# A change to a kernel

A Trainium2 kernel in raw Bass. Each change is traced through the code before it is run; then its result is given, and at the end why.

## The inputs

From the reference program:

~~~python
D_MODEL = 1024
BATCH = 1
SEQ = 256
DEPTH = 1
D_MIX = D_MODEL
ATTN_HEAD_DIM = 64
ATTN_HEADS = (D_MIX // 2) // ATTN_HEAD_DIM
ATTN_KV_HEADS = 2
ATTN_WIDTH = ATTN_HEADS * ATTN_HEAD_DIM
ATTN_KV_WIDTH = ATTN_KV_HEADS * ATTN_HEAD_DIM
WINDOW = 128
BLOCK = 128
ROPE_THETA = 10000.0
GLA_HEADS = 4
GLA_WIDTH = D_MIX - ATTN_WIDTH
GLA_DV = GLA_WIDTH // GLA_HEADS
GLA_DK = GLA_DV // 2
GLA_QK_WIDTH = GLA_HEADS * GLA_DK
GLA_GATE_RANK = 16
GLA_GATE_TAU = 16.0
GLA_CHUNK = 64
D_FF = 2816
PLE_DIM = 256
EPS = 1e-6
IN_SIZES = (ATTN_WIDTH, ATTN_KV_WIDTH, ATTN_KV_WIDTH,
            GLA_QK_WIDTH, GLA_QK_WIDTH, GLA_WIDTH, GLA_GATE_RANK, GLA_WIDTH)
D_IN = sum(IN_SIZES)
DEPTH_2 = 2
N_AB_LAYERS = (DEPTH_2 + 1) // 2
N_C_LAYERS = DEPTH_2 // 2
M_HEADS = 4
M_QK_DIM = 64
M_V_DIM = 128
M_CHUNK = 64
GATE_SOFTCAP = 15.0
G_HEADS = 4
G_K_DIM = 128
G_V_DIM = 128
G_CHUNK = 64
SHORT_CONV = 4
C_HEADS = 8
C_K_DIM = D_MODEL // C_HEADS
C_V_DIM = D_MODEL // C_HEADS
C_CHUNK = 32
def setup_inputs(seed=0):
    out = dict(first_inputs(seed))
    for name, value in second_inputs(seed + 1).items():
        if name != "x":
            out[name + "_2"] = value
    return out
def setup_inputs(seed=0):
    import zlib
    import numpy as np
    out = dict(_drawn_inputs(seed))
    spreads = {}
    factors = {'q_norm': 6.104,
     'k_norm': 5.215,
     'attn_sinks': 31.34,
     'ple_gate_norm': 3.801,
     'ffn_conv_b_2': 2.739}
    for name, (base, spread) in spreads.items():
        noise = np.random.default_rng([zlib.crc32(name.encode()), seed]).standard_normal(out[name].shape)
        drawn = base * np.exp(spread * noise) if base else spread * noise
        out[name] = __import__('jax').numpy.asarray(drawn.astype(out[name].dtype))
    for name, factor in factors.items():
        out[name] = (out[name] * factor).astype(out[name].dtype)
    return out
~~~

## The kernel

This version passes the check below. Parts that the changes do not touch are left out, as marked.

~~~python
from contextlib import ExitStack
import numpy as np
import concourse.bass as bass
from concourse import mybir
F32 = mybir.dt.float32
F32R = mybir.dt.float32r
U32 = mybir.dt.uint32
ALU = mybir.AluOpType
ACT = mybir.ActivationFunctionType
AX_X = mybir.AxisListType.X
P = 128
SEQ = 256
NT = SEQ // P
D = 1024
KC = D // P
F = 2816
FC = F // P
GROUP = 256
GROUPS = F // GROUP
BANK = 512
# ... lines 21 to 25 left out
PARTS = [("ffn0", 3 * GROUPS), ("mix0", 10), ("mix0o", 4), ("ffn1", 3 * GROUPS), ("emb", 1), ("ple", 4),
         ("ab", 15), ("abo", 4), ("ffn2", 3 * GROUPS), ("hg", 16), ("hgo", 4), ("ffn3", 3 * GROUPS)]
# ... lines 28 to 30 left out
def shape_constants():
# ... lines 32 to 39 left out
    ang = (np.arange(SEQ, dtype=np.float32)[:, None] * freq[None, :]).reshape(NT, P, 32)
# ... lines 41 to 49 left out
class Steps:
    def __init__(self, nc, ctx, numbered):
        self.nc, self.ctx, self.numbered = nc, ctx, numbered
        self.sems, self.count, self.made = {}, {}, {}
# ... lines 54 to 57 left out
    def did(self, engine, name):
        assert name not in self.made, name
        self.count[engine] = self.count.get(engine, 0) + 1
        self.made[name] = (f"{engine}_done", self.count[engine])
# ... lines 62 to 67 left out
def build(nc, A, out, numbered, stop=None):
    const_at, _ = shape_constants()
    ctx = ExitStack()
    with ctx:
        steps = Steps(nc, ctx, numbered)
        after = steps.after
        def sb(name, shape, dt=F32):
            return ctx.enter_context(nc.sbuf_tensor(name, shape, dt))
        def sem(name):
            return ctx.enter_context(nc.semaphore(name))
# ... lines 78 to 80 left out
        xh = sb("xh", [P, KC, SEQ], F32R)
        xl = sb("xl", [P, KC, SEQ], F32R)
        hidh = sb("hidh", [P, 2, 2, SEQ], F32R)
        hidl = sb("hidl", [P, 2, 2, SEQ], F32R)
# ... lines 85 to 90 left out
        psum = ctx.enter_context(nc.psum_tensor("psum", [P, 8, BANK], F32))
# ... lines 92 to 100 left out
        def bank(b, a=0, n=BANK):
            return psum[:, b, a:a + n]
# ... lines 103 to 107 left out
        cg = arena[:, 2048:4096].rearrange("p (a g c t) -> p a g c t", a=2, g=2, c=2)
# ... lines 109 to 111 left out
        taps = sb("taps", [P, 2, 4, 2 * FC])
# ... lines 113 to 120 left out
        conv_mid = sem("conv_mid")
        conv_one = sem("conv_one")
        conv_all = sem("conv_all")
# ... lines 124 to 183 left out
        def sp_ffn(sp, n):
# ... lines 185 to 191 left out
            s += 3 * (GROUPS - 3)
            for m in (0, 1):
                sp_gate_up(sp, s + 2 * m, 0, n, GROUPS - 2 + m)
            for m in range(3):
                sp_down(sp, s + 4 + m, 0, n, GROUPS - 3 + m)
        def ffn_loop(eng, body):
            body(0)
            with eng.Fori(1, GROUPS // 2 - 1) as i:
# ... lines 200 to 218 left out
        def three(pe_out, sh, sl, mh, ml, start, stop):
            nc.tensor.matmul(pe_out, sh, mh, start=start, stop=False, skip_group_check=True)
            nc.tensor.matmul(pe_out, sh, ml, start=False, stop=False, skip_group_check=True)
            return nc.tensor.matmul(pe_out, sl, mh, start=False, stop=stop, skip_group_check=True)
# ... lines 223 to 239 left out
        def act_rstds(act, name, r, total, count):
            nc.scalar.activation(r, total, ACT.Ln, scale=1.0 / count, bias=eps_col).then_inc(*steps.did("act", f"{name}.log"))
            act.wait_ge(*after(f"{name}.log"))
            nc.scalar.activation(r, r, ACT.Exp, scale=-0.5).then_inc(*steps.did("act", name))
        def pool_rstd(pool, name, total, n, count, scratch):
            nc.gpsimd.tensor_scalar(scratch, total, 1.0 / count, EPS, ALU.mult, ALU.add)\
# ... lines 246 to 269 left out
        def act_squares(act, src, total, t, b, done):
            nc.scalar.activation(cut(nrm, t, b), src, ACT.Square, scale=float(D) ** -0.5, accum_out=total[:, 2 * t + b:2 * t + b + 1])\
                .then_inc(*steps.did("act", done))
# ... lines 273 to 497 left out
                    pe_idle_products(pe, 6, 4)
                piece(0, 1)
                pe.wait_ge(*after(f"{X}.xl01"))
                piece(0, 2)
            first, second = IDLE_BANK.get(X, (4, 4))
            pe_idle_products(pe, IDLE_TURN.get(X, 0), first)
            pe_turn_second(pe, X)
            pe_idle_products(pe, IDLE_TURNED.get(X, 0), second)
            if piece:
                piece(0, 3)
                for k in range(4):
                    if k % 2 == 0:
                        wait_turned(pe, X, k // 2)
                    piece(1, k)
        def wait_turned(pe, X, b):
            pe.wait_ge(*after(f"{X}.xl1{b}"))
        def pe_piece(pe, p, hi, lo, start, i=0, tile=None):
            pe.wait_ge(lo_done, p + 1 + 2 * RING * i)
            wh, wl = weights(p, 1, D)
            for t, b in BANKS:
                if tile in (None, t):
                    tok, col = slice(t * P, t * P + P), slice(b * BANK, b * BANK + BANK)
                    last = three(bank(2 * t + b), hi[:, tok], lo[:, tok], wh[:, 0, col], wl[:, 0, col], start=start, stop=False)
            if tile != 0:
                last.then_inc(used, 1)
        def pe_last_pieces(pe, X, p, parts, split=(), ready={}):
            following = dict(steps_of).get(X)
            early = EARLY_TURN.get(X) if following else None
            rest = [n for n in range(len(parts)) if n not in split]
            order = [(0, b, n) for b in range(2) for n in split]
            order += [(0, b, n) for b in range(2) for n in rest]
            order += [(1, b, n) for b in range(2) for n in range(len(parts))]
            waited = set()
            for t, b, n in order:
                if n not in waited:
                    waited.add(n)
                    if n in ready:
                        pe.wait_ge(*ready[n])
                    pe.wait_ge(lo_done, p + n + 1)
                if (t, b, n) == (1, 1, early):
                    pe_turn_first(pe, following)
                hi, lo = parts[n]
                tok, col = slice(t * P, t * P + P), slice(b * BANK, b * BANK + BANK)
                wh, wl = weights(p + n, 1, D)
                last = three(bank(2 * t + b), hi[:, tok], lo[:, tok], wh[:, 0, col], wl[:, 0, col],
                             start=False, stop=(n == len(parts) - 1))
                if (t, b) == (1, 1):
                    last.then_inc(used, 1)
                elif n == len(parts) - 1:
                    last.then_inc(*steps.did("pe", f"{X}.acc{t}{b}"))
        def pe_out(pe, part, k, tile=None):
            if k == 0 and tile is None:
                wait_turned(pe, part, 0)
            pe_piece(pe, 2 * first_slot[part] + k, xh[:, k, :], xl[:, k, :], k == 0, tile=tile)
        def pe_out_last(pe, part):
            wait_turned(pe, part, 1)
            first = 4
            for k in range(4, first):
                pe_out(pe, part, k)
            pe_last_pieces(pe, part, 2 * first_slot[part] + first, [(xh[:, k, :], xl[:, k, :]) for k in range(first, 8)])
        def pe_unit(pe, p, rows=(), columns=(), shape=(4, 512), which=(0, 1, 2, 3), tile=None):
            for k in which:
                pe.wait_ge(lo_done, p + k + 1)
                wh, wl = weights(p + k, shape[0] // 2, shape[1])
                for kk in range(2):
                    kc = 2 * k + kk
                    for c0, c1, outs, starts in rows:
                        for t in range(NT) if tile is None else (tile,):
                            tok = slice(t * P, t * P + P)
                            last = three(outs[t], xh[:, kc, tok], xl[:, kc, tok], wh[:, kk, c0:c1], wl[:, kk, c0:c1],
                                         start=(kc == 0 and starts[t]), stop=(kc == KC - 1))
                    for c0, o, starts in columns:
                        c1 = c0 + o.shape[0]
                        last = three(o, wh[:, kk, c0:c1], wl[:, kk, c0:c1], xh[:, kc, :], xl[:, kc, :],
                                     start=(kc == 0 and starts), stop=(kc == KC - 1))
                if tile != 0:
                    last.then_inc(used, 1)
        def out_splits(split, eng, part, which):
            for k in which:
                split(eng, 2 * first_slot[part] + k, (2, D))
        def splits(split, eng, p, shape=(4, 512), which=(0, 1, 2, 3)):
            for k in which:
                split(eng, p + k, shape)
        def pe_gate_up(pe, n, g, q, p, i):
            if not isinstance(g, int) or n * GROUPS + g >= 2:
                pe.wait_ge(hid_lo, g + n * GROUPS - 1)
            for k in range(4):
                if isinstance(g, int) and g == 0 and k % 2 == 0:
                    wait_turned(pe, f"ffn{n}", k // 2)
                pe.wait_ge(lo_done, p + k + 1 + 2 * RING * i)
                wh, wl = weights(p + k, 2, 512)
                for kk in range(2):
                    kc = 2 * k + kk
                    for c in range(2):
                        for j in range(2):
                            col = slice(256 * j + 128 * c, 256 * j + 128 * c + 128)
                            last = three(psum[:, 4 + 2 * q + c, 256 * j:256 * j + 256], wh[:, kk, col],
                                         wl[:, kk, col], xh[:, kc, :], xl[:, kc, :],
                                         start=(kc == 0 and j == 0), stop=(kc == KC - 1))
                last.then_inc(used, 1)
        def pe_down(pe, n, g, q, p, i):
            pe.wait_ge(hid_lo, g + n * GROUPS + 1)
            for c in range(2):
                pe_piece(pe, p + c, hidh[:, q, c, :], hidl[:, q, c, :], False, i)
        def pe_ffn(pe, n):
            X = f"ffn{n}"
            p = 2 * first_slot[X]
            pe_between(pe, X)
            pe_gate_up(pe, n, 0, 0, p, 0)
            for b in range(4):
                nc.tensor.matmul(bank(b), zero_r[:, :], xh[:, 0:2, :], start=True, stop=True, skip_group_check=True)
            def body(i):
                for half in range(2):
                    q = p + 4 + 6 * half
                    pe_gate_up(pe, n, i * 2 + half + 1, (half + 1) % 2, q, i)
                    pe_down(pe, n, i * 2 + half, half, q + 4, i)
            ffn_loop(pe, body)
            b = tail_at(p)
            for m in range(2):
                pe_gate_up(pe, n, GROUPS - 2 + m, 1 - m, b + 4 * m, 0)
            pe_down(pe, n, GROUPS - 3, 0, b + 8, 0)
            pe.wait_ge(hid_lo, n * GROUPS + GROUPS - 1)
            if n == 1:
                pe_turn_p(pe)
            pe_last_pieces(pe, X, b + 10, [(hidh[:, q, c, :], hidl[:, q, c, :]) for q in (1, 0) for c in range(2)],
                           split=(0, 1), ready={2: (hid_lo, n * GROUPS + GROUPS)})
        def tail_at(p):
            return p + 4 + 6 * (GROUPS - 3)
        def act_hidden(act, n, g, q, p, i):
            G0 = n * GROUPS
            first = isinstance(g, int) and g == 0
            act.wait_ge(used, p + 2 * RING * i - (0 if first else 2))
            if n < 2:
                nc.scalar.activation(sg[:, q], psum[:, 4 + 2 * q:6 + 2 * q, 0:256], ACT.Silu).then_inc(sg_ready, 1)
                return
            for j in range(2):
                for c in range(2):
# ... lines 635 to 642 stand in the diff
        def dve_hidden(dve, n, g, q, i):
            G0 = n * GROUPS
            if n < 2:
                dve.wait_ge(sg_ready, g + G0 + 1)
# ... lines 647 to 665 stand in the diff
            if not (isinstance(g, int) and g < 2):
                act.wait_ge(used, p - 6 + 2 * RING * i)
            nc.scalar.activation(hidh[:, q], hp[:, q], ACT.Copy).then_inc(hid_hi, 1)
        def dve_hid_lo(dve, n, g, q):
            dve.wait_ge(hid_hi, g + n * GROUPS + 1)
            nc.vector.tensor_tensor(hidl[:, q], hp[:, q], hidh[:, q].bitcast(F32), ALU.subtract).then_inc(hid_lo, 1)
        def act_ffn(act, n, following):
            p = 2 * first_slot[f"ffn{n}"]
            def body(i):
                for half in range(2):
                    q, g = p + 4 + 6 * half, i * 2 + half
                    early = 4 if isinstance(g, int) and g == 0 else 2
                    for k in range(early):
                        split_hi(act, q + k, i=i)
                    act_hidden(act, n, g, half, q, i)
                    for k in range(early, 4):
                        split_hi(act, q + k, i=i)
                    act_hid_hi(act, n, g, half, q, i)
                    for k in range(4, 6):
                        split_hi(act, q + k, shape=(2, D), i=i)
            ffn_loop(act, body)
            b, g = tail_at(p), GROUPS - 1
            tail_splits = lambda *which: [split_hi(act, b + k) for k in which]
            tail_splits(0, 1)
            act_hidden(act, n, g - 2, 0, b, 0)
            tail_splits(2, 3)
            act_hid_hi(act, n, g - 2, 0, b, 0)
            tail_splits(4, 5, 6, 7)
            act_hidden(act, n, g - 1, 1, b + 6, 0)
            act_hid_hi(act, n, g - 1, 1, b + 6, 0)
            tail_splits(8, 9, 10, 11, 12)
            act_hidden(act, n, g, 0, b + 10, 0)
            tail_splits(13)
            act_hid_hi(act, n, g, 0, b + 16, 0)
            first_pieces(split_hi, act, following, (0, 1))
            if n == 1:
                act_turn_p(act)
        def dve_ffn(dve, n, following):
            p = 2 * first_slot[f"ffn{n}"]
            def body(i):
                for half in range(2):
                    q, g = p + 4 + 6 * half, i * 2 + half
                    early = 4 if isinstance(g, int) and g == 0 else 2
                    for k in range(early):
                        split_lo(dve, q + k, i=i)
                    dve_hidden(dve, n, g, half, i)
                    for k in range(early, 4):
                        split_lo(dve, q + k, i=i)
                    dve_hid_lo(dve, n, g, half)
                    for k in range(4, 6):
                        split_lo(dve, q + k, shape=(2, D), i=i)
            ffn_loop(dve, body)
            b, g = tail_at(p), GROUPS - 1
            tail_splits = lambda *which: [split_lo(dve, b + k) for k in which]
            tail_splits(0, 1)
            dve_hidden(dve, n, g - 2, 0, 0)
            tail_splits(2, 3)
            dve_hid_lo(dve, n, g - 2, 0)
            tail_splits(4, 5, 6, 7)
            dve_hidden(dve, n, g - 1, 1, 0)
            dve_hid_lo(dve, n, g - 1, 1)
            tail_splits(8, 9, 10, 11, 12)
            dve_hidden(dve, n, g, 0, 0)
            tail_splits(13)
            dve_hid_lo(dve, n, g, 0)
            first_pieces(split_lo, dve, following, (0, 1))
            if n == 1:
                dve_turn_p(dve)
        def rows(a):
            return a.rearrange("p (b n) -> p b n", b=2)
        def more_pieces(split, eng, st):
            if st in ("ple", "ab"):
                first_pieces(split, eng, st, (4, 5))
        def first_pieces(split, eng, st, which):
            for k in which if st in stages else ():
                if st in ("ple", "ab"):
                    first, shape = (2 * first_slot["emb"], (2, D)) if st == "ple" else (2 * first_slot["ab"], (8, 16))
                    split(eng, first + k, shape if k < 2 else (4, 512) if st == "ab" else (2, D))
                else:
                    split(eng, 2 * first_slot[st] + k)
# ... lines 746 to 793 left out
        def pe_a_proj(pe):
# ... lines 795 to 801 left out
            pe_unit(pe, piece_at(X, 2), columns=[(0, bank(5, 0, 256), True), (128, bank(5, 256, 256), False),
                                                 (256, psum[0:16, 6, 0:256], True)], shape=(4, 272))
        def act_a_rows(act):
            act.wait_ge(used, piece_at("mix0", 2))
            sq = sqa.rearrange("p (t n) -> p t n", t=NT)
            nc.scalar.activation(sq[:, :, 0:512], psum[:, 0:2, :], ACT.Square).then_inc(*steps.did("act", "a.sq"))
            nc.scalar.activation(sq[:, :, 512:640], psum[:, 2:4, 0:128], ACT.Square).then_inc(*steps.did("act", "a.sk"))
            nc.scalar.activation(av, psum[:, 2:4, 128:256], ACT.Copy).then_inc(*steps.did("act", "a.v"))
# ... lines 810 to 818 left out
        def dve_a_rows(dve):
# ... lines 820 to 822 left out
            nc.vector.tensor_tensor(kn.rearrange("p (t k d) -> p t k d", t=2, k=2),
                                    psum[:, 2:4, 0:128].rearrange("p t (k d) -> p t k d", k=2),
                                    r[:, :, 8:10].unsqueeze(3).broadcast_to([P, 2, 2, 64]), ALU.mult)\
                .then_inc(*steps.did("dve", "a.kn"))
            nc.vector.tensor_tensor(qn.rearrange("p (t k d) -> p t k d", t=2, k=8),
                                    psum[:, 0:2, :].rearrange("p t (k d) -> p t k d", k=8),
# ... lines 829 to 870 left out
        def act_a_turned(act):
            act.wait_ge(*after("a.T"))
            nc.scalar.activation(rows(qT), psum[:, 0:2, :], ACT.Copy).then_inc(*steps.did("act", "a.qT"))
# ... lines 874 to 984 left out
        def dve_g_k(dve):
            dve.wait_ge(used, piece_at("mix0", 3))
            nc.vector.tensor_copy(gk, bank(5)).then_inc(*steps.did("dve", "g.k"))
            nc.vector.tensor_copy(glrT, psum[0:16, 6, 0:256]).then_inc(*steps.did("dve", "g.rT"))
# ... lines 989 to 1088 left out
        def dve_g_put(dve, s):
# ... lines 1090 to 1092 left out
            if n == 0:
                nc.vector.tensor_copy(g_cross, psum[:, b:b + 2, 0:256]).then_inc(*steps.did("dve", "g.put0"))
# ... lines 1095 to 1097 left out
            at, new = g_at.rearrange("p q n -> p (q n)"), psum[:, b:b + 2, :].rearrange("p q n -> p (q n)")
# ... lines 1099 to 1152 left out
        def act_g_square(act):
            act.wait_ge(*after("g.O"))
            nc.scalar.activation(osq.rearrange("p (t n) -> p t n", t=NT), psum[:, 4:6, :], ACT.Square)\
                .then_inc(*steps.did("act", "g.osq"))
        def dve_g_out(dve):
# ... lines 1158 to 1161 left out
            nc.vector.tensor_tensor(sil, psum[:, 4:6, :], sil, ALU.mult).then_inc(*steps.did("dve", "g.og"))
# ... lines 1163 to 1283 left out
        def pe_ple(pe):
            pe.wait_ge(*after("emb.xl"))
            p = 2 * first_slot["emb"]
            for c in range(2):
                pe.wait_ge(lo_done, p + c + 1)
                wh, wl = weights(p + c, 1, D)
                for t, b in BANKS:
                    tok, col = slice(t * P, t * P + P), slice(b * BANK, b * BANK + BANK)
                    last = three(bank(4 + 2 * t + b), xh[:, 4 + c, tok], xl[:, 4 + c, tok], wh[:, 0, col], wl[:, 0, col],
# ... lines 1293 to 1296 left out
        def made(t):
            return psum[:, 4 + 2 * t:6 + 2 * t, :]
# ... lines 1299 to 1362 left out
        def dve_conv_rest(dve, name):
            b = conv_banks(name)
            for k in (2, 1, 0):
                dve.wait_ge(*after(f"{name}.c{k + 1}"))
                lag = 3 - k
                for c in range(4):
                    y = Y[name][:, c * 256 + lag:c * 256 + 256]
                    last = nc.vector.scalar_tensor_tensor(y, bank(b[c // 2], (c % 2) * 256, 256 - lag), conv_tap(name, k, c), y,
# ... lines 1371 to 1375 left out
        def pe_ab_first(pe):
            def piece(t, k):
                if k == (0 if t else 2):
                    if t == 1:
                        wait_turned(pe, "ab", 1)
                    for m in range(2):
                        pe.wait_ge(lo_done, ab_p["small"] + m + 1)
                        wh, wl = weights(ab_p["small"] + m, 4, 16)
                        for kk in range(4):
                            kc = 4 * m + kk
                            tok = slice(t * P, t * P + P)
                            last = three(bank(7, t * 16, 16), xh[:, kc, tok], xl[:, kc, tok], wh[:, kk, :], wl[:, kk, :],
                                         start=(kc == 0 and t == 0), stop=(kc == KC - 1))
# ... lines 1389 to 1429 left out
        def pe_gate_sums(pe):
# ... lines 1431 to 1446 left out
            pe.wait_ge(*after("gate.col"))
# ... lines 1448 to 1452 left out
        def dve_gate_rows(dve):
            dve.wait_ge(*after("gate.col"))
            dve.wait_ge(*after("gate.rowm"))
            c, x4 = by_t(gcum), mE.rearrange("p (k n) -> p k n", k=4)
            r4 = psum[:, 4:6, :].rearrange("p b (k n) -> p (b k) n", k=2)
# ... lines 1458 to 1461 left out
        def dve_delta_exponents(dve):
# ... lines 1463 to 1465 left out
            nc.vector.tensor_tensor(heads4(dE0), psum[:, 6:8, :].rearrange("p t (k d) -> p t k d", k=4),
# ... lines 1467 to 1489 left out
        def dve_m_v(dve):
            dve.wait_ge(used, ab_p["mv"] + 4)
            dve.wait_ge(*after("gate.ei"))
            nc.vector.tensor_tensor(heads4(mvE), psum[:, 0:2, :].rearrange("p t (k d) -> p t k d", k=4), spread_heads(gei), ALU.mult)\
# ... lines 1494 to 1527 left out
        def dve_m_out(dve):
# ... lines 1529 to 1536 left out
            nc.vector.tensor_tensor(m4, psum[:, 2:4, :].rearrange("p t (k d) -> p t k d", k=4), spread_heads(m_den), ALU.mult)\
# ... lines 1538 to 1556 left out
        def act_row_squares(act, name, sq):
            act.wait_ge(*after(f"{name}.R"))
            b = ROW_BANKS[name]
            nc.scalar.activation(by_t(sq), psum[:, b:b + 2, :], ACT.Square).then_inc(*steps.did("act", f"{name}.sq"))
# ... lines 1561 to 1563 left out
        def dve_row_scale(dve, name, dst, r, ready, done):
# ... lines 1565 to 1567 left out
            nc.vector.tensor_tensor(heads4(dst), psum[:, b:b + 2, :].rearrange("p t (k d) -> p t k d", k=4), spread_heads(r), ALU.mult)\
                .then_inc(*steps.did("dve", done))
        def pool_delta(pool):
            for name, ss, count, r in (("m", m_ss, P, m_r), ("dk", k_ss, 1, k_r), ("dq", q_ss, 1, q_r)):
                pool.wait_ge(*after(f"{name}.ss"))
                pool_rstd(pool, f"{name}.rr", ss, 8, count, r)
# ... lines 1574 to 1577 left out
            for name, a, at, done in (("m.sig", arena[:, 9216:10240], 0, "m.sigg"), ("d.gate", gtmp, 512, "ab.last")):
                pool.wait_ge(*after(name))
                nc.gpsimd.tensor_tensor(by_t(a), by_t(a), g[:, at:at + 512].unsqueeze(1).broadcast_to([P, NT, 512]), ALU.mult)\
                    .then_inc(*steps.did("pool", done))
# ... lines 1582 to 1603 left out
        def dve_delta_matrices(dve):
            dve.wait_ge(*after("dE"))
            def decayed(name, b, dst):
                dve.wait_ge(*after(f"{name}.p"))
                nc.vector.tensor_tensor(by_t(dst), psum[:, b:b + 2, :], by_t(dE), ALU.mult).then_inc(*steps.did("dve", name))
# ... lines 1609 to 1629 left out
        def act_delta_start(act):
            for name, dst, b in (("dN", dN, 0), ("dX", dX, 4)):
                act.wait_ge(*after(f"{name}.T"))
                nc.scalar.activation(by_t(dst), psum[:, b:b + 2, :], ACT.Copy).then_inc(*steps.did("act", name))
# ... lines 1634 to 1779 left out
        def act_ab(act):
# ... lines 1781 to 1812 left out
            nc.scalar.activation(by_t(arena[:, 9216:10240]), psum[:, 6:8, :], ACT.Sigmoid).then_inc(*steps.did("act", "m.sig"))
            S("dg", (2,))
            for name, dst, b in (("kT2", kT2, 4), ("kbT", kbT, 6), ("qT2", qT2, 2)):
                act.wait_ge(*after(f"{name}.T"))
                nc.scalar.activation(rows(dst), psum[:, b:b + 2, :], ACT.Copy).then_inc(*steps.did("act", name))
# ... lines 1818 to 1822 left out
            nc.scalar.activation(by_t(gtmp), psum[:, 6:8, :], ACT.Silu).then_inc(*steps.did("act", "d.gate"))
# ... lines 1824 to 1833 left out
        def dve_ab(dve):
# ... lines 1835 to 1842 left out
            nc.vector.tensor_copy(gcum, bank(7, 0, 16)).then_inc(*steps.did("dve", "gate.col"))
# ... lines 1844 to 1895 left out
        HW = 4 * SEQ
# ... lines 1897 to 1905 left out
        wide2 = lambda b: psum[:, b:b + 2, :].rearrange("p b n -> p (b n)")
# ... lines 1907 to 1929 left out
        def act_h_forget(act, u):
# ... lines 1931 to 1938 left out
            for x in range(4):
                t = slice(x * SEQ, x * SEQ + SEQ)
                col = slice(4 * u + x, 4 * u + x + 1)
                nc.scalar.activation(hb[u][:, t], hb[u][:, t], ACT.Ln, scale=rest[:, col], bias=lb[:, col])\
                    .then_inc(*steps.did("act", f"hf{u}.ln{x}"))
        def dve_h_key(dve, u):
            dve.wait_ge(*after(f"hf{u}.k"))
            dve.wait_ge(*after("lb.rest"))
            for x in range(4):
                t = slice(x * SEQ, x * SEQ + SEQ)
                last = nc.vector.tensor_scalar(hk[u][:, t], hk[u][:, t], rest[:, 4 * u + x:4 * u + x + 1], None, ALU.mult)
            last.then_inc(*steps.did("dve", f"hk{u}"))
        def dve_h_decay(dve, u, x):
            dve.wait_ge(*after(f"hf{u}.ln{x}"))
            t = slice(x * SEQ, x * SEQ + SEQ)
            nc.vector.tensor_tensor_scan(hb[u][:, t], ones.broadcast_to([P, SEQ]), hb[u][:, t], 0.0, ALU.mult, ALU.add)\
# ... lines 1955 to 1959 left out
        def act_h_v(act, u):
# ... lines 1961 to 1963 left out
            nc.scalar.activation(mix[:, :, 512 * u:512 * u + 512], psum[:, b:b + 2, :], ACT.Copy, scale=float(P) ** -0.5)\
                .then_inc(*steps.did("act", f"hv{u}"))
        def act_h_gate(act, u):
# ... lines 1967 to 1971 left out
            nc.scalar.activation(by_t(h_sil[u]), psum[:, b:b + 2, :], ACT.Silu).then_inc(*steps.did("act", f"hs{u}"))
# ... lines 1973 to 2051 left out
        def act_h_square(act, u):
            act.wait_ge(*after(f"h{u}.O"))
            b = O_BANK[u]
            nc.scalar.activation(by_t(h_sq[u]), psum[:, b:b + 2, :], ACT.Square).then_inc(*steps.did("act", f"ho{u}.sq"))
# ... lines 2056 to 2063 left out
        def dve_h_out_gain(dve, u):
# ... lines 2065 to 2067 left out
            nc.vector.tensor_tensor(mix[:, :, 512 * u:512 * u + 512], psum[:, b:b + 2, :],
# ... lines 2069 to 2219 left out
        def pool_params(pool):
            loads = [(const[:, P:], A["const"][:, P:])]
            for l in range(2):
                w = A["ffn_conv_w_2"][l].rearrange("k (c n) -> (k c) n", n=P)
                loads.append((staged[0:4 * FC, 2 * l, :], w[0:4 * FC]))
                loads.append((staged[0:2 * FC, 2 * l + 1, :], w[4 * FC:6 * FC]))
                loads.append((staged[2 * FC:4 * FC, 2 * l + 1, :], A["ffn_conv_b_2"][l].rearrange("(c n) -> c n", n=P)))
# ... lines 2227 to 2241 left out
        def pe_params(pe):
            pe.wait_ge(params, PARAMS)
            for b in range(5):
                n = 4 * FC if b < 4 else 82
                last = nc.tensor.transpose(bank(6 + b // 4, (b % 4) * P, n), staged[0:n, b, :], ident[0:n, 0:n])
            last.then_inc(*steps.did("pe", "params.T"))
        def dve_params(dve):
            dve.wait_ge(*after("params.T"))
            for l in range(2):
                for b in range(2):
                    nc.vector.tensor_copy(taps[:, l, 2 * b:2 * b + 2, :],
                                          bank(6, (2 * l + b) * P, 4 * FC).rearrange("p (k c) -> p k c", k=2))
# ... lines 2254 to 2360 left out
def kernel(**inputs):
# ... lines 2362 to 2367 left out
    def program(numbered):
# ... lines 2369 to 2371 left out
        out = nc.dram_tensor("out_0", (1, SEQ, D), F32, kind="ExternalOutput").ap()
# ... lines 2373 to 2377 left out
~~~

## The check

Each version is built for the chip and then run in the instruction-level simulator with its race detector on. The run must end, and the outputs must be finite and agree with the reference within bounds. A version can fail by a data race, a semaphore race, a deadlock, NaN or inf, wrong values, a read of memory that it has not written, or a refusal by the build. The simulator fills memory that was never written with NaN and refuses most reads of bytes that still belong to an earlier tile. The race detector takes semaphore waits and drains, with what follows from them, as order. Queue order serves between TensorE's matmuls and transposes, except in the row-tile case below; on another engine it does not order a compute instruction's write after an earlier compute instruction's read, whatever the distance. It also counts as data races, when nothing orders them, two engines on one PSUM bank and 32-partition quadrant, reads included; two matmuls from different row tiles of one tiling mode into one bank and quadrant; and two Pool instructions in which different Q7 cores both read or both write the same 16 partitions, the cores being counted from each operand's start partition. A wait on an engine's compute instruction covers its earlier compute instructions. Most reads of SBUF or PSUM bytes last written under another tensor's name are refused, padding included.

## Change 1, to the kernel above

~~~diff
--- before.py
+++ after.py
@@ -635,8 +635,8 @@
                     f = g * 2 + (FC * j + c)
                     last = nc.scalar.activation(cg[:, q, j, c, :], psum[:, 4 + 2 * q + c, 256 * j:256 * j + 256],
                                                 ACT.Identity, scale=tap(n, 2, f), bias=tap(n, 3, f))
-            last.then_inc(conv_mid, 1)
-            act.wait_ge(conv_all, g + (G0 - 2 * GROUPS) + 1)
+                last.then_inc(conv_mid, 1)
+            act.wait_ge(conv_all, 2 * g + 2 * (G0 - 2 * GROUPS) + 1)
             nc.scalar.activation(sg[:, q], cg[:, q, 0], ACT.Silu).then_inc(sg_ready, 1)
         def tap(n, k, f):
             return taps[:, n - 2, k, bass.ds(f, 1)]
@@ -647,19 +647,21 @@
                 nc.vector.tensor_tensor(hp[:, q], psum[:, 4 + 2 * q:6 + 2 * q, 256:512], sg[:, q], ALU.mult)\
                     .then_inc(hp_ready, 1)
                 return
-            dve.wait_ge(conv_mid, g + (G0 - 2 * GROUPS) + 1)
-            for k, done in ((1, conv_one), (0, conv_all)):
-                if k == 0:
-                    dve.wait_ge(conv_one, g + (G0 - 2 * GROUPS) + 1)
-                lag = 2 - k
-                for j in range(2):
+            for j in range(2):
+                count = 2 * g + 2 * (G0 - 2 * GROUPS) + j + 1
+                dve.wait_ge(conv_mid, count)
+                for k, done in ((1, conv_one), (0, conv_all)):
+                    if k == 0:
+                        dve.wait_ge(conv_one, count)
+                    lag = 2 - k
                     for c in range(2):
                         y = cg[:, q, j, c, lag:SEQ]
                         last = nc.vector.scalar_tensor_tensor(
                             y, psum[:, 4 + 2 * q + c, 256 * j:256 * j + SEQ - lag], tap(n, k, g * 2 + (FC * j + c)), y,
                             ALU.mult, ALU.add)
-                last.then_inc(done, 1)
+                    last.then_inc(done, 1)
             dve.wait_ge(sg_ready, g + G0 + 1)
+            dve.wait_ge(conv_all, 2 * g + 2 * (G0 - 2 * GROUPS) + 2)
             nc.vector.tensor_tensor(hp[:, q], cg[:, q, 1], sg[:, q], ALU.mult).then_inc(hp_ready, 1)
         def act_hid_hi(act, n, g, q, p, i):
             act.wait_ge(hp_ready, g + n * GROUPS + 1)
~~~

### Trace

1. The diff, hunk by hunk.
 - Hunk 1a, `act_hidden`, path n >= 2: `last.then_inc(conv_mid, 1)` moves inside `for j in range(2)`. It touches semaphore `conv_mid`, buffer `cg[:, q, j]` and PSUM banks 4+2q and 5+2q.
 - Hunk 1b: the ScalarE wait on `conv_all` becomes `2 * g + 2 * (G0 - 2 * GROUPS) + 1`, ahead of the Silu that reads `cg[:, q, 0]`.
 - Hunk 2a, `dve_hidden`: j becomes the outer loop and k the inner. The waits on `conv_mid` and `conv_one` use `count`, and `conv_one` and `conv_all` now rise once per j.
 - Hunk 2b: a new VectorE wait for `conv_all` at `2 * g + 2 * (...) + 2`, before the product into `hp[:, q]`.

2. Values of the counts. `GROUPS` is 2816/256 = 11.
 - For n=2, `G0` = 22 and the base term is 0.
 - Group 0: ScalarE raises `conv_mid` to 1 after j=0 and to 2 after j=1. VectorE waits for 1, then 2.
 - Group 5, reached inside the Fori with i=2, half=1: before it each semaphore stands at 10, and the waits are 11 and 12.
 - Group 10, in the tail: the waits are 21 and 22.
 - For n=3, `G0` = 33 and the base is 22. Group 0 waits for 23 and 24, and group 10 ends at 44.
 - Two increments per group over 11 groups give 22 per layer, which agrees. `2 * g` on a loop expression has the same form as the existing `g * 2`. No count is short.

3. Can the new waits form a cycle?
 - ScalarE issues both j passes before it waits for `conv_all` 2g+1.
 - VectorE needs `conv_mid` 2g+1 for j=0. It then does k=1, raises `conv_one` to 2g+1, waits for that, does k=0 and raises `conv_all` to 2g+1.
 - ScalarE then runs the Silu and raises `sg_ready`.
 - VectorE meanwhile needs `conv_mid` 2g+2, which ScalarE has already issued without waiting for VectorE. It ends with `sg_ready` and `conv_all` 2g+2.
 - Every awaited increment lies behind work that needs nothing later, so no cycle is seen.

4. Is the data in `cg` ordered?
 - The Silu reads `cg[:, q, 0]` after `conv_all` 2g+1, which is carried by the last k=0 instruction of j=0, the final writer of that half. A wait on an instruction covers its earlier ones, so c=0 is covered as well.
 - The product reads `cg[:, q, 1]` after `conv_all` 2g+2, which is the self-wait added by hunk 2b. The Trainium skill's page on VectorE perf modes says the pipeline flush is not a data-visibility fence, so this self-wait matters, and it is present.
 - Between k=1 and k=0 within one j, `dve.wait_ge(conv_one, count)` orders the read-modify-write of `y`.
 - While ScalarE writes `cg[:, q, 1]`, VectorE modifies only `cg[:, q, 0]`. These are disjoint bytes of SBUF.
 - The SBUF dataflow holds.

5. Could one wait be met by different increments?
 - `conv_mid` rises only on ScalarE in the printed code, and `conv_one` and `conv_all` only on VectorE, each in queue order.
 - A count of 2g+1 is reached by one particular instruction. Other uses in the omitted lines, if any, cannot be read here. No semaphore race shows in the printed lines.

6. PSUM. Does the earlier `conv_mid` increment let VectorE into a bank that ScalarE still uses? The ScalarE instructions for one group come in this order:
 - j=0, c=0 reads `psum[:, 4 + 2*q + 0, 0:256]`
 - j=0, c=1 reads bank 5+2q, columns 0:256, and raises `conv_mid` to 2g+1
 - j=1, c=0 reads bank 4+2q, columns 256:512
 - j=1, c=1 reads bank 5+2q, columns 256:512, and raises `conv_mid` to 2g+2

 So the j index selects columns inside a bank and not the bank itself. Both halves j sit in the same two banks. This agrees with `pe_gate_up`, which writes `psum[:, 4 + 2 * q + c, 256 * j:256 * j + 256]`.

7. The VectorE side for j=0, with the numbers of ffn2 group 0, q=0:
 - `dve.wait_ge(conv_mid, 1)` is met when the ScalarE instruction for j=0, c=1 completes.
 - k=1: lag 1, c=0 reads `psum[:, 4, 0:255]` and c=1 reads `psum[:, 5, 0:255]`.
 - k=0: lag 2, reads `psum[:, 4, 0:254]` and `psum[:, 5, 0:254]`.

 At that moment ScalarE has the j=1 reads of `psum[:, 4, 256:512]` and `psum[:, 5, 256:512]` to run. Each covers all 128 partitions, hence all four quadrants.

8. Does anything order these two streams?
 - On the ScalarE side there is no wait between the j=0 and j=1 activations. The next one is `act.wait_ge(conv_all, ...)`, after all four.
 - On the VectorE side the first wait that covers the j=1 activations is `dve.wait_ge(conv_mid, 2)`, and it stands after all four j=0 instructions.
 - `dve.wait_ge(conv_one, 1)` is met by VectorE's own work and says nothing of ScalarE.
 - So ScalarE's j=1, c=0 read of bank 4 and VectorE's j=0, k=1, c=0 read of bank 4 have no path between them in either direction.
 - Disjoint columns do not help. The Trainium skill's PSUM page states that two engines on one bank and 32-partition quadrant collide, read against read included and at other addresses too, and asks for guards by bank. The check counts exactly that as a data race.

9. The removed form for comparison. The single increment followed the fourth activation, so VectorE's first PSUM access came after ScalarE's last in that group. That order is what the change takes away. The conflict recurs for q=1 on banks 6 and 7 and in every group of ffn2 and ffn3. Paths with n < 2 return before these lines.

10. Remaining places.
 - PE reuse of the banks: `pe_gate_up` waits for `hid_lo` at `g + n * GROUPS - 1`, which follows `hp` and so all of that group's convolution reads. The final product comes after `conv_all` 2g+2, and that is unchanged in effect.
 - Operand legality: `scalar_tensor_tensor` keeps one PSUM tensor input, with `y` in SBUF. The Silu reads SBUF as before. No new semaphore or buffer is introduced.
 - The values computed per element are the same four terms in the same order.

11. Weighing. The counts, the SBUF order and the absence of a cycle all hold, so a hang or wrong arithmetic is not expected in the simulator. The fault is the pair of unordered accesses to banks 4 and 5 first, in ffn2 group 0: ScalarE's j=1 activations against VectorE's j=0 taps. No wait relates them on any schedule, so the race detector should report a PSUM bank conflict. The forecast is a failure by data race.

Verdict before the run: it fails with a data race (chance of passing: 4 in 100).

### Result

The version failed with a data race.

~~~text
PsumBankConflict: PSUM bank conflict (core 0): DVE READ(psum) and the earlier Activation READ(psum) both use PSUM bank 4, partitions 0-31, and nothing orders them: the earlier instruction is Activation instruction #458 and engine DVE is only synchronized with Activation instructions through #457.
Prior Instruction I-1864 : ACT Activation out=[dt.float32@arena_set+2560:[[13824, 128], [1, 256]]] in=[dt.float32@psum_set+2304:[[4096, 128], [1, 256]], dt.float32@taps_set+154:[[352, 128], [1, 1]], dt.float32@taps_set+110:[[352, 128], [1, 1]], 0] func=ActivationFunctionType.Identity 
Current Instruction I-3923 : DVE TensorScalarPtr wait:S[conv_mid]>=1 out=[dt.float32@arena_set+2049:[[13824, 128], [1, 255]]] in=[dt.float32@psum_set+2048:[[4096, 128], [1, 255]], dt.float32@taps_set+44:[[352, 128], [1, 1]], dt.float32@arena_set+2049:[[13824, 128], [1, 255]]] op0=AluOpType.mult reverse0=False op1=AluOpType.add reverse1=False apply_transpose=False is_tensor_scalar_addr=False is_scalar_tensor_tensor=True is_tensor_tensor_scan=False negate_second_output=False 
~~~

## Trying a fix

Step 8 found this: VectorE's wait for `conv_mid` >= 1 covers ScalarE only through #457, the j=0, c=1 activation. #458 is the j=1, c=0 read of bank 4 at column 256, unordered against VectorE's j=0 tap. One wait for both halves' count before VectorE's first tap supplies the order.

~~~diff
--- before.py
+++ after.py
@@ -648,7 +648,7 @@
                     .then_inc(hp_ready, 1)
                 return
+            dve.wait_ge(conv_mid, 2 * g + 2 * (G0 - 2 * GROUPS) + 2)
             for j in range(2):
                 count = 2 * g + 2 * (G0 - 2 * GROUPS) + j + 1
-                dve.wait_ge(conv_mid, count)
                 for k, done in ((1, conv_one), (0, conv_all)):
                     if k == 0:
~~~

All four activations now precede VectorE's first tap, so the shared banks change hands once per group. ScalarE's `Silu` reads only SBUF and may still run beside the j=1 taps, which keeps the split. ScalarE issues both increments before waiting for `conv_all`, so no cycle arises. The next group's increments follow `hp_ready`, hence this wait. A hidden fault in left-out lines is the remaining risk, and a small one. Chance of passing: 94 in 100.

The patched version passed the check.

The run passed, so the bank order holds in the simulator's check; the patched version was not run on a chip. The patch cures the fault, but gives up the overlap of ScalarE's j=1 activations with VectorE's j=0 taps. The early `Silu` is kept. The first of the two `conv_mid` increments no longer releases any wait: moving the increment back after both loops, with the counts fitted, would give the same order.

## Why change 1 failed

The deciding rule is in the check and on the Trainium skill's PSUM page: two engines on one bank and 32-partition quadrant conflict when nothing orders their accesses, even for reads of disjoint columns. Before the change one increment followed all four activations, which protected these reads.

The skill page says such read-read overlap on trn2 raises `PSUM_COLLISION` and mostly returns wrong data, so on a chip the failing version would be expected to end in that error, mostly with wrong values, whenever the accesses coincide (not run).

The trace in hindsight. The forecast of the trace was right. Step 6 decided it by finding that j picks columns inside a shared bank, and steps 7 and 8 then named the exact pair. The recount agrees with step 2: 22 increments per layer, and 44 at the end of ffn3. In the patched version `conv_one` and `conv_all` keep their counts, while the wait for `conv_mid` goes straight to the second value of each group: 2 for group 0, 12 for group 5, 22 for group 10, and 24 at the start of ffn3. Step 5 left other uses of the semaphores in omitted lines open. The patched version passed with the same increments, which settles that doubt, and the cycle question of step 3, for the simulator's check.

To carry over. When a per-group semaphore is split so that a second engine starts on half of a PSUM result early, check that the halves lie in different banks (or quadrants), not merely different columns. Where they share a bank and quadrant, order every access of the two engines to it. Here that means holding the second engine's first access to the shared banks until the first engine's last one. Work that reads only SBUF can keep the split.
